# A change to a kernel

A Trainium2 kernel in raw Bass. Each change is traced through the code before it is run; then its result is given, and at the end why.

## The inputs

From the reference program:

~~~python
D_MODEL = 1024
BATCH = 1
SEQ = 512
DEPTH = 1
DEC_BATCH = 1
DEC_SEQ = 32
PAST_LEN = 1024
CHUNK = 64
N_META = 16
CONV_CH = 512
CONV_WIDTH = 31
SB_HEADS = 8
SB_HEAD_DIM = 64
SB_WIDTH = SB_HEADS * SB_HEAD_DIM
MIX_WIDTH = CONV_CH + SB_WIDTH
IN_WIDTH = 2 * CONV_CH + 3 * SB_WIDTH
Q_BLOCK = 128
N_GROUPS = 4
EXPERTS_PER_GROUP = 8
N_EXPERTS = N_GROUPS * EXPERTS_PER_GROUP
TOP_K = 2
D_EXPERT = 256
EPS = 1e-6
kernel_name = 'hymba_conformer_stickbreak_hmoe_stream'
_drawn_inputs = setup_inputs
def setup_inputs(seed: int = 0) -> dict:
    key = jax.random.key(seed)
    ks = jax.random.split(key, 24)
    f32 = jnp.float32
    nrm = lambda k, shape, s: jax.random.normal(k, shape, f32) * s
    return {
        'x_prompt': nrm(ks[0], (BATCH, SEQ, D_MODEL), 1.0),
        'x_sample': nrm(ks[1], (DEC_BATCH, DEC_SEQ, D_MODEL), 1.0),
        'cache_k': nrm(ks[2], (DEPTH, DEC_BATCH, PAST_LEN, SB_HEADS, SB_HEAD_DIM), 1.0),
        'cache_v': nrm(ks[3], (DEPTH, DEC_BATCH, PAST_LEN, SB_HEADS, SB_HEAD_DIM), 1.0),
        'cache_conv': nrm(ks[4], (DEPTH, DEC_BATCH, CONV_WIDTH - 1, CONV_CH), 0.5),
        'meta_tokens': nrm(ks[5], (N_META, D_MODEL), 1.0),
        'g_mix': 1.0 + nrm(ks[6], (DEPTH, D_MODEL), 0.02),
        'w_in': nrm(ks[7], (DEPTH, D_MODEL, IN_WIDTH), D_MODEL ** -0.5),
        'conv_w': nrm(ks[8], (DEPTH, CONV_WIDTH, CONV_CH), CONV_WIDTH ** -0.5),
        'conv_b': nrm(ks[9], (DEPTH, CONV_CH), 0.02),
        'conv_ln_g': 1.0 + nrm(ks[10], (DEPTH, CONV_CH), 0.02),
        'conv_ln_b': nrm(ks[11], (DEPTH, CONV_CH), 0.02),
        'g_sb': 1.0 + nrm(ks[12], (DEPTH, SB_WIDTH), 0.02),
        'w_out': nrm(ks[13], (DEPTH, MIX_WIDTH, D_MODEL), MIX_WIDTH ** -0.5),
        'g_ffn': 1.0 + nrm(ks[14], (DEPTH, D_MODEL), 0.02),
        'w_router_group': nrm(ks[15], (DEPTH, D_MODEL, N_GROUPS), D_MODEL ** -0.5),
        'b_router_group': nrm(ks[16], (DEPTH, N_GROUPS), 0.01),
        'w_router_expert': nrm(ks[17], (DEPTH, D_MODEL, N_EXPERTS), D_MODEL ** -0.5),
        'b_router_expert': nrm(ks[18], (DEPTH, N_EXPERTS), 0.01),
        'w_expert_in': nrm(ks[19], (DEPTH, N_EXPERTS, D_MODEL, 2 * D_EXPERT), D_MODEL ** -0.5),
        'w_expert_out': nrm(ks[20], (DEPTH, N_EXPERTS, D_EXPERT, D_MODEL), D_EXPERT ** -0.5),
        'g_final': 1.0 + nrm(ks[21], (D_MODEL,), 0.02),
    }
def setup_inputs(seed=0):
    import zlib
    import numpy as np
    out = dict(_drawn_inputs(seed))
    spreads = {}
    factors = {'conv_ln_b': 3.663,
     'g_ffn': 2.726,
     'b_router_group': 8.0,
     'b_router_expert': 4.091,
     'g_final': 2.749}
    for name, (base, spread) in spreads.items():
        noise = np.random.default_rng([zlib.crc32(name.encode()), seed]).standard_normal(out[name].shape)
        drawn = base * np.exp(spread * noise) if base else spread * noise
        out[name] = __import__('jax').numpy.asarray(drawn.astype(out[name].dtype))
    for name, factor in factors.items():
        out[name] = (out[name] * factor).astype(out[name].dtype)
    return out
~~~

## The kernel

This version passes the check below. Parts that the changes do not touch are left out, as marked.

~~~python
from contextlib import ExitStack
import concourse.bass as bass
from concourse import mybir
ALU = mybir.AluOpType
ACT = mybir.ActivationFunctionType
AX = mybir.AxisListType
F32 = mybir.dt.float32
F32R = mybir.dt.float32r
BF16 = mybir.dt.bfloat16
I32 = mybir.dt.int32
U32 = mybir.dt.uint32
P = 128
D = 1024
KD = D // P
CC = 512
NI = CC // P
HEADS, HD = 8, 64
META, SEQ, TS, PAST = 16, 512, 32, 1024
TP = META + SEQ
S0 = TP + 16
COLS = S0 + TS
HALF = COLS // 2
ROWS = [P, P, P, P, COLS - 4 * P]
NC = len(ROWS)
TAPS = 31
HIST = TAPS - 1
UW = HIST + TP + HIST + TS
US = HIST + TP
EPS = 1e-6
NEG = -1.0e30
ZCLAMP = 30.0
NG, EPG, NE, FE = 4, 8, 32, 256
TILE = 64
NTILE = COLS // TILE
BIGF = 65536.0
PAIRS = NE // 2
RING = 3
TAPS_EARLY = (13, 13, 13, 50)
TAPS_STEP = 2
LN_STEP = 24
LAG = 5
POOL_ADDS = (0,)
POOL_NORMS = (0, 1)
WSLOTS = 6
WARM = 12
HSLOTS = 3
MORE_TURNED, MORE_XT, MORE_GU, MORE_SIL, MORE_ACT, MORE_ACT_TURNED, MORE_ACT_T, MORE_ROWS, MORE_SCALED = range(1, 10)
MORE = MORE_SCALED
def build(nc, x_prompt, x_sample, cache_k, cache_v, cache_conv, meta, g_mix, w_in, conv_w, conv_b,
          ln_g, ln_b, g_sb, w_out, g_ffn, w_rg, b_rg, w_re, b_re, w_ei, w_eo, g_fin,
          y_p, y_s, nk_p, nv_p, ncv_p, nk_s, nv_s, ncv_s):
    with ExitStack() as ctx:
        def sb(name, shape, dt=F32):
            return ctx.enter_context(nc.sbuf_tensor(name, shape, dt))
        def sem(name):
            return ctx.enter_context(nc.semaphore(name))
        ps = ctx.enter_context(nc.psum_tensor("ps", [P, 8, 512], F32))
        x = sb("x", [P, NC, D])
        def sb_rounded(name, cols):
            with nc.sbuf_tensor(name, [P, cols], F32R) as t:
                return t
        low_r = sb_rounded("low_r", 4608)
        low = sb("low", [P, 14256])
        cw_r = sb_rounded("cw_r", 4608 + 1024 * HSLOTS)
        cw = sb("cw", [P, 8192])
        big_r = sb_rounded("big_r", 1024 * WSLOTS)
        big = sb("big", [P, 4 * 6144])
        lowf = low[:, :]
        ht = lowf[:, 0:4608].rearrange("p (k t) -> p k t", k=KD)
        qk = lowf[:, 4608:9216].rearrange("p (k t) -> p k t", k=KD)
        vflat = lowf[:, 9216:11776]
        v = vflat.rearrange("p (c n) -> p c n", c=NC)
        uflat = lowf[:, 11776:14256]
# ... lines 74 to 83 left out
        cwt = sb("cwt", [P, NI, TAPS])
        stat = sb("stat", [P, 48])
        stat_o = sb("stat_o", [P, NC * HEADS])
        nhalf = sb("nhalf", [P, 1])
# ... lines 88 to 95 left out
        def part(lo, n):
            return big[:, lo:lo + n]
        win = [part(s * 1024, 1024).rearrange("p (k n) -> p k n", k=KD) for s in range(WSLOTS)]
        wv = part(6144, 4096).rearrange("p (k n) -> p k n", k=KD)
# ... lines 100 to 125 left out
        osq = part(10752, NC * CC).rearrange("p (c n) -> p c n", c=NC)
        h2 = [vflat[:, 0:1024], uflat[:, 0:1024]]
        gff = uflat[:, 1024:2048]
        sq2 = vflat[:, 1024:2048]
        wrt = vflat[:, 2048:2048 + KD * (NG + NE)].rearrange("p (k n) -> p k n", k=KD)
# ... lines 131 to 139 left out
        GU_BANK = (2, 3, 7)
# ... lines 141 to 146 left out
        def late(lo, n):
            return cw[:, 3072 + lo:3072 + lo + n]
        def early(lo, n):
            return rest[:, 1672 + lo:1672 + lo + n]
# ... lines 151 to 185 left out
        h2_dram = nc.dram_tensor("h2_dram", (COLS, D), F32, kind="Internal").ap()
        tab_dram = nc.dram_tensor("tab_dram", (COLS * NE, 4), F32, kind="Internal").ap()
        y_dram = nc.dram_tensor("y_dram", (2 * COLS, D), F32, kind="Internal").ap()
# ... lines 189 to 202 left out
        dve_chain = sem("dve_chain")
        var_ready = sem("var_ready")
        rstd_ready = sem("rstd_ready")
# ... lines 206 to 252 left out
        res_done = sem("res_done")
        x2_ready = sem("x2_ready")
        ssq2_ready = sem("ssq2_ready")
        h2_ready = sem("h2_ready")
        h2_turned = sem("h2_turned")
        h2t_ready = sem("h2t_ready")
        logit_done = sem("logit_done")
        h2_stored = [sem(f"h2_stored{b}") for b in range(2)]
# ... lines 261 to 311 left out
        ROOTS_BEFORE = NC + 2 + NC
        N_CONST = 16
        EARLY_CONST = 9
# ... lines 315 to 334 left out
        NS = len(steps)
# ... lines 336 to 344 left out
        def pair_loop(eng, step, tail=0):
            for g in range(RING):
                step(g, g, 0)
            rounds = (PAIRS - tail) // RING
            with eng.Fori(1, rounds) as n:
                for s in range(RING):
                    step(n * RING + s, s, n)
            for g in range(rounds * RING, PAIRS):
                step(g, g % RING, g // RING)
        def peeled(g):
            return isinstance(g, int)
        def by_partition(t, k):
            return t.rearrange("p (q k) -> p k q", k=k)
        def each_further_tile(eng, tile, before=lambda: None):
            eng.wait_ge(ent_ready, 1)
            most = eng.value_load(cnt[0:1, NE:NE + 1], min_val=0, max_val=COLS)
# ... lines 361 to 372 left out
        def _(sp):
# ... lines 374 to 381 left out
            def load_x(c):
                lo = P * c - META
                sp.dma_start(x[:, c, :], xp[lo:lo + P]).then_inc(x_loaded[c], 16)
# ... lines 385 to 434 left out
            sp.dma_start(wrt[:, :, NG:], w_re[0].rearrange("(p k) n -> p k n", p=P)).then_inc(router_loaded, 16)
            sp.dma_start(gff, g_ffn[0:1].broadcast_to([P, D])).then_inc(router_loaded, 16)
            sp.dma_start(bias36[:, 0:NG], b_rg[0:1].broadcast_to([P, NG])).then_inc(router_loaded, 16)
            sp.dma_start(bias36[:, NG:], b_re[0:1].broadcast_to([P, NE])).then_inc(router_loaded, 16)
            def load_wi(g, s, half):
                q = 2 * s + half
                if not peeled(g) or g >= RING:
                    sp.wait_ge(gu_done, g - RING + 1)
                e = bass.ds(g * 2 + half, 1)
                sp.dma_start(wi[q], w_ei[0, e].rearrange("a (p k) n -> p (a k) n", p=P)).then_inc(wi_loaded[q], 16)
            def load_wo(g, s):
                if not peeled(g) or g >= RING:
                    sp.wait_ge(y_done, g - RING + 1)
                for half in range(2):
                    q = 2 * s + half
                    e = bass.ds(g * 2 + half, 1)
                    sp.dma_start(wo[q], w_eo[0, e].rearrange("a (p k) n -> p (a k) n", p=P)).then_inc(wo_loaded[q], 16)
            load_wi(0, 0, 0)
            load_wi(0, 0, 1)
            for c in range(NC):
                if c == 4:
                    sp.wait_ge(res_done, NC)
                    load_wi(2, 2, 0)
                sp.wait_ge(h2_ready, c + 1)
                sp.dma_start(h2_dram[P * c:P * c + ROWS[c], :], h2[c % 2][0:ROWS[c], :]).then_inc(h2_stored[c % 2], 16)
                if c == 0:
                    load_wo(0, 0)
# ... lines 462 to 465 left out
            sp.wait_ge(logit_done, NC)
            sp.wait_ge(h2_stored[0], 16 * 3)
            sp.wait_ge(gathered[0], 16)
            load_wi(2, 2, 1)
            sp.wait_ge(h2_stored[1], 16 * 2)
            sp.wait_ge(tab_ready, 2)
            load_wo(2, 2)
            def step(g, s):
                load_wi(g, s, 0)
                load_wi(g, s, 1)
                load_wo(g, s)
# ... lines 477 to 485 left out
            def more(n, e, t):
                sp.wait_ge(more_free, n + 1)
                sp.dma_start(more_tab, tab_dram[bass.ds(t * (TILE * NE), TILE * NE), :].rearrange(
                    "(s m) f -> s m f", m=NE)[:, bass.ds((e % 2) * PAIRS + e // 2, 1), :].rearrange(
                    "s m f -> s (m f)")).then_inc(more_loaded, 16)
                sp.dma_start(wi[0], w_ei[0, bass.ds(e, 1)].rearrange("a (p k) n -> p (a k) n", p=P)).then_inc(more_loaded, 16)
                sp.dma_start(wo[0], w_eo[0, bass.ds(e, 1)].rearrange("a (p k) n -> p (a k) n", p=P)).then_inc(more_loaded, 16)
# ... lines 493 to 502 left out
            for c in range(NC):
                if c in POOL_NORMS:
                    sp.wait_ge(yo2_ready, POOL_NORMS.index(c) + 1)
                else:
                    sp.wait_ge(yo_ready, c + 1 - sum(q < c for q in POOL_NORMS))
                if c == 0:
                    sp.dma_start(y_p[0, 0:P - META], yo[c][META:P, :]).then_inc(yo_stored, 16)
# ... lines 510 to 516 left out
        def _(pool):
            done = [0]
            def const(ins):
                done[0] += 1
                ins.then_inc(const_ready, 1)
            def settled():
                pool.wait_ge(const_ready, done[0])
# ... lines 524 to 535 left out
            def keep(t, op, mult, fill=0.0):
                const(pool.affine_select(out=t, in_=t, pattern=[[-mult, P]], compare_op=op, fill=fill,
                                         base=0, channel_multiplier=mult))
# ... lines 539 to 545 left out
            def root(t):
                roots[0] += 1
                pool.wait_ge(var_ready, roots[0])
                pool.tensor_tensor(t, t, nhalf[0:t.shape[0], :].broadcast_to(list(t.shape)), ALU.pow).then_inc(rstd_ready, 1)
            for c in range(NC):
                root(stat[0:ROWS[c], 24 + c:25 + c])
# ... lines 552 to 554 left out
            def lower(j):
                slot = win[j % WSLOTS]
                pool.wait_ge(w_hi_ready, j + 1)
                pool.tensor_tensor(w_lo[j % WSLOTS], slot, w_hi[j % HSLOTS].bitcast(F32), ALU.subtract).then_inc(w_lo_ready, 1)
# ... lines 559 to 613 left out
            pool.wait_ge(res_done, 1)
            def iota(out, pattern, base=0, by_partition=0):
                pool.iota(out, pattern, base=base, channel_multiplier=by_partition,
                          allow_small_or_imprecise_dtypes=True).then_inc(zero_ready, 1)
# ... lines 618 to 632 left out
            pool.wait_ge(tab_ready, 1)
            pool.wait_ge(h2_stored[0], 16 * 3)
            pool.wait_ge(h2_stored[1], 16 * 2)
            pool.wait_ge(zero_ready, EARLY_CONST + 3)
            def gather(g, s):
                if not peeled(g) or g >= RING:
                    pool.wait_ge(xg_turned, g - RING + 1)
                pool.tensor_copy(idx[s], tab[:, bass.ds(g, 1), 0:1].rearrange("p a f -> p (a f)")).then_inc(idx_ready, 1)
                pool.wait_ge(idx_ready, g + 1)
                pool.sem_inc(pool_passed, 1)
                pool.indirect_dma_start(
                    out=xg[s], out_offset=None, in_=h2_dram,
                    in_offset=bass.IndirectOffsetOnAxis(ap=idx[s].bitcast(U32), axis=0),
                    bounds_check=COLS - 1, oob_is_err=False).then_inc(gathered[s], 16)
            def gates(g, s):
                if not peeled(g) or g >= RING:
                    pool.wait_ge(yg_ready, g - RING + 1)
                if peeled(g) and g == 0:
                    pool.wait_ge(tab_ready, 2)
                pool.tensor_copy(gat[s], tab[:, bass.ds(g, 1), 2:3].rearrange("p a f -> p (a f)")).then_inc(gat_ready, 1)
            def scatter(g, s, n):
                if not peeled(g) or g >= RING:
                    pool.wait_ge(scattered[s], n * 16)
                pool.tensor_copy(oidx[s], tab[:, bass.ds(g, 1), 1:2].rearrange("p a f -> p (a f)")).then_inc(oidx_ready, 1)
                pool.wait_ge(oidx_ready, g + 1)
                pool.wait_ge(yg_ready, g + 1)
                pool.sem_inc(pool_passed, 1)
                pool.indirect_dma_start(
                    out=y_dram, out_offset=bass.IndirectOffsetOnAxis(ap=oidx[s].bitcast(U32), axis=0),
                    in_=yg[s], in_offset=None, bounds_check=2 * COLS - 1,
                    oob_is_err=False).then_inc(scattered[s], 16)
            def step(g, s, n):
                gather(g, s)
                gates(g - LAG + RING, (s - LAG) % RING)
                scatter(g - LAG, (s - LAG) % RING, n - 2 if s < LAG - RING else n - 1)
# ... lines 668 to 686 left out
            def more(n, e, t):
# ... lines 688 to 704 left out
                pool.sem_inc(more_free, 1)
            def table():
                pool.memset(fill, BIGF).then_inc(pool_chain, 1)
                pool.wait_ge(pool_chain, 3)
                pool.dma_start(tab_dram.rearrange("(p r) f -> p (r f)", p=P), fill).then_inc(tab_filled, 16)
                pool.wait_ge(tab_filled, 16)
                for k in range(2):
                    for c in range(NC):
                        w = ROWS[c]
                        pool.indirect_dma_start(
                            out=tab_dram, out_offset=bass.IndirectOffsetOnAxis(ap=adr[k][0:w, c:c + 1].bitcast(U32), axis=0),
                            in_=ent[k][0:w, c, :], in_offset=None, bounds_check=COLS * NE - 1,
                            oob_is_err=False).then_inc(tab_stored, 16)
                pool.wait_ge(tab_stored, 16 * 2 * NC)
                pool.sem_inc(more_free, 1)
            each_further_tile(pool, more, table)
            pool.sem_inc(experts_done, 1)
            def scale_out(c):
                pool.wait_ge(scaled, POOL_NORMS.index(c) + 1)
                pool.wait_ge(gfn_loaded, 16)
                pool.tensor_tensor(yo[c], yo[c], gfn, ALU.mult).then_inc(yo2_ready, 1)
# ... lines 726 to 736 left out
        def _(pe):
# ... lines 738 to 740 left out
            def turn_input(c):
                w = ROWS[c]
                pe.wait_ge(h_ready, c + 1)
                if c >= 2:
                    pe.wait_ge(ht_ready, c - 1)
                pt = ps[:, 2 * (c % 2):2 * (c % 2) + 2, :].rearrange("p b (k t) -> p (b k) t", t=P)
                for k in range(KD):
                    mm = pe.transpose(pt[:, k, 0:w], h1[c % 2][0:w, P * k:P * k + P], ident[0:w, 0:w])
                mm.then_inc(h_turned, 1)
# ... lines 750 to 879 left out
            def mean():
                pe.wait_ge(o_ready, max(ended[0], ended[1]))
                pe.wait_ge(ln_summed, NI - 1)
                for half in range(2):
                    mm = pe.matmul(ps[:, 6 + half, 0:HALF], nones[:, :], lnt[:, HALF * half:HALF * half + HALF],
                                   start=True, stop=True)
                mm.then_inc(mean_done, 1)
            def variance():
                pe.wait_ge(ln_summed, 2 * (NI - 1))
                for half in range(2):
                    mm = pe.matmul(ps[:, 6 + half, 0:HALF], nones[:, :], lnr[:, HALF * half:HALF * half + HALF],
                                   start=True, stop=True)
                mm.then_inc(var_done, 1)
# ... lines 893 to 922 left out
            pe.wait_ge(o_ready, 2 + HEADS)
            def project(c, ks, ns=range(2)):
                w = ROWS[c]
                if w < P:
                    for k in ks:
                        for n in ns:
                            mm = pe.matmul(ps[w * n:w * n + w, 4 + n, :], mixt[:, k, P * c:P * c + w],
                                           wout[:, k, 512 * n:512 * n + 512], start=k == 0, stop=k == KD - 1,
                                           skip_group_check=True)
                    mm.then_inc(res_done, 1)
                    return
                for n in ns:
                    for k in ks:
                        mm = pe.matmul(ps[0:w, 4 + 2 * (c % 2) + n, :], mixt[:, k, P * c:P * c + w],
                                       wout[:, k, 512 * n:512 * n + 512], start=k == 0, stop=k == KD - 1,
                                       skip_group_check=True)
                if ks.stop == KD and ns.stop == 2:
                    mm.then_inc(res_done, 1)
            project(0, range(NI))
# ... lines 942 to 952 left out
            def turn_h2(c):
                w = ROWS[c]
                pe.wait_ge(h2_ready, c + 1)
                if c >= 1:
                    pe.wait_ge(h2t_ready, c)
                else:
                    pe.wait_ge(co_ready, 2)
                pt = ps[:, 0:2, :].rearrange("p b (k t) -> p (b k) t", t=P)
                for k in range(KD):
                    mm = pe.transpose(pt[:, k, 0:w], h2[c % 2][0:w, P * k:P * k + P], ident[0:w, 0:w])
                mm.then_inc(h2_turned, 1)
            def logits(c):
                if c == 0:
                    pe.wait_ge(router_loaded, 16 * 5)
                    pe.wait_ge(mixb_ready, NC)
                if c >= 2:
                    pe.wait_ge(at_ready, c - 1)
                w = ROWS[c]
                pe.wait_ge(h2t_ready, c + 1)
                for k in range(KD):
                    mm = pe.matmul(ps[0:w, 2 + c % 2, 0:36], h2t[:, k, P * c:P * c + w], wrt[:, k, :],
                                   start=k == 0, stop=k == KD - 1, skip_group_check=True)
                mm.then_inc(logit_done, 1)
            def positions(c):
                w = ROWS[c]
                pe.wait_ge(picks_ready, c + 1)
                for a in range(c + 1):
                    r = ROWS[a]
                    mm = pe.matmul(ps[0:w, 2 + c % 2, 64:64 + NE], (tril if a == c else onesb)[0:r, 0:w],
                                   mb[0:r, NE * a:NE * a + NE], start=a == 0, stop=a == c, skip_group_check=True)
                mm.then_inc(pos_done, 1)
            def totals():
                pe.wait_ge(x2_ready, NC + 1)
                for c in range(NC):
                    w = ROWS[c]
                    mm = pe.matmul(ps[:, 5, 0:NE], onesb[0:w, :], mb[0:w, NE * c:NE * c + NE],
                                   start=c == 0, stop=c == NC - 1, skip_group_check=True)
                mm.then_inc(pos_done, 1)
            def table(c):
                w = ROWS[c]
                pe.wait_ge(places_ready, c + 1)
                pe.wait_ge(entries_ready, c + 1)
                if c == 0:
                    pe.wait_ge(x2_ready, 4)
                for half in range(2):
                    for k in range(2):
                        mm = pe.matmul(ps[TILE * half:TILE * half + TILE, 6, 0:2 * PAIRS], place[c][0:w, k, :],
                                       entry[c][0:w, k].rearrange("p f (g h) -> p h f g", h=2)[:, half],
                                       start=k == 0 and c == 0, stop=k == 1 and c == NC - 1, skip_group_check=True)
                if c == NC - 1:
                    mm.then_inc(tab_summed, 1)
            def gate_table():
                pe.wait_ge(gentry_ready, NC)
                for c in range(NC):
                    w = ROWS[c]
                    for half in range(2):
                        for k in range(2):
                            mm = pe.matmul(ps[TILE * half:TILE * half + TILE, 7, 0:PAIRS], place[c][0:w, k, :],
                                           gentry[c][0:w, k].rearrange("p (g h) -> p h g", h=2)[:, half],
                                           start=k == 0 and c == 0, stop=k == 1 and c == NC - 1, skip_group_check=True)
                mm.then_inc(gates_summed, 1)
            def busy(n):
                for _ in range(n):
                    pe.matmul(ps[:, 7, 0:P], ident[:, :], ident[:, :], start=True, stop=True)
            project(0, range(NI, KD))
            project(1, range(NI, KD))
            turn_h2(0)
            pe.wait_ge(x2_ready, 1)
            project(2, range(KD), range(1))
            logits(0)
            turn_h2(1)
            project(2, range(KD), range(1, 2))
            logits(1)
            pe.wait_ge(x2_ready, 2)
            project(3, range(KD), range(1))
            turn_h2(2)
            positions(0)
            project(3, range(KD), range(1, 2))
            positions(1)
            logits(2)
            pe.wait_ge(x2_ready, 3)
            project(4, range(KD))
            turn_h2(3)
            positions(2)
            logits(3)
            turn_h2(4)
            positions(3)
            logits(4)
            pe.wait_ge(x2_ready, 4)
            for c in range(3):
                table(c)
            busy(4)
            positions(4)
            totals()
            table(3)
            table(4)
            busy(WARM)
            gate_table()
            def turn(g, s, n):
                pe.wait_ge(gathered[s], n * 16 + 16)
                if not peeled(g) or g >= 1:
                    pe.wait_ge(xt_ready, g)
                for k in range(KD):
                    mm = pe.transpose(ps[:, k // 4, P * (k % 4):P * (k % 4) + P], xg[s][:, P * k:P * k + P], ident[:, :])
                mm.then_inc(xg_turned, 1)
            def gate_up(g, s, n):
                for half in range(2):
                    pe.wait_ge(wi_loaded[2 * s + half], n * 16 + 16)
                pe.wait_ge(xt_ready, g + 1)
                if peeled(g) and g == 2:
                    pe.wait_ge(tab_ready, 2)
                if not peeled(g) or g >= RING:
                    pe.wait_ge(act_ready, g - RING + 1)
                for k in range(KD):
                    for half in range(2):
                        mm = pe.matmul(ps[TILE * half:TILE * half + TILE, GU_BANK[s], :],
                                       xt[s][:, k, TILE * half:TILE * half + TILE], wi[2 * s + half][:, k, :],
                                       start=k == 0, stop=k == KD - 1, skip_group_check=True)
                mm.then_inc(gu_done, 1)
            def turn_act(g):
                pe.wait_ge(act_ready, g + 1)
                if not peeled(g) or g >= 1:
                    pe.wait_ge(act_t_ready, g)
                for k in range(2):
                    mm = pe.transpose(ps[:, 6, P * k:P * k + P], gact[:, P * k:P * k + P], ident[:, :])
                mm.then_inc(act_turned, 1)
# ... lines 1079 to 1094 left out
            def step(g, s, n):
                gate_up(g, s, n)
                if not (peeled(g) and g == PAIRS - 1):
                    turn(g + 1, (s + 1) % RING, n if s + 1 < RING else n + 1)
                turn_act(g)
                down(g, s, n)
# ... lines 1101 to 1130 left out
        def _(act):
            def square_sum(out, src, acc):
                return act.activation(out, src, ACT.Square, accum_out=acc)
            def sumsq_input(c):
                w = ROWS[c]
                act.wait_ge(x_loaded[c], 32 if c in (0, 4) else 16)
                if c >= 1:
                    act.wait_ge(ssq_ready, c)
                square_sum(sq1[0:w, :], x[0:w, c, :], stat[0:w, c:c + 1]).then_inc(ssq_ready, 1)
            def copy_v(c):
                w = ROWS[c]
                act.wait_ge(v_done, c + 1)
                if w == P:
                    act.copy(v[0:w, c, :], ps[0:w, 4 + c % 2, :]).then_inc(v_ready, 1)
                    return
                for n in range(2):
                    act.copy(v[0:w, c, CC // 2 * n:CC // 2 * n + CC // 2], ps[w * n:w * n + w, 4 + n, 0:CC // 2]).then_inc(v_ready, 1)
# ... lines 1148 to 1157 left out
            def upper(j):
                act.wait_ge(win_loaded[j % WSLOTS], 16 * (j // WSLOTS + 1))
                if j >= HSLOTS:
                    act.wait_ge(proj_done, j - HSLOTS + 1)
                act.copy(w_hi[j % HSLOTS], win[j % WSLOTS]).then_inc(w_hi_ready, 1)
# ... lines 1163 to 1187 left out
            def weights(s):
                st = steps[s]
                (r0, r1), n = st["rows"], st["n"]
                act.wait_ge(zr_ready, s + 1)
                if s >= 3:
                    act.wait_ge(av_done, s - 2)
                act.activation(wt[s % 3][r0:r1, 0:n], ps[r0:r1, s % 4, 0:n], ACT.Exp).then_inc(w_ready, 1)
# ... lines 1195 to 1228 left out
            def copy_h2t(c):
                w = ROWS[c]
                act.wait_ge(h2_turned, c + 1)
                act.copy(h2t[:, :, P * c:P * c + w],
                         ps[:, 0:2, :].rearrange("p b (k t) -> p (b k) t", t=P)[:, :, 0:w]).then_inc(h2t_ready, 1)
            def sumsq_x2(c):
                w = ROWS[c]
                act.wait_ge(x2_ready, c + 1)
                if c >= 1:
                    act.wait_ge(ssq2_ready, c)
                if w == P:
                    square_sum(sq2[0:w, :], x[0:w, c, :], stat[0:w, 8 + c:9 + c]).then_inc(ssq2_ready, 1)
                    return
                square_sum(sq2[0:w, 0:512], x[0:w, c, 0:512], stat[0:w, 8 + c:9 + c]).then_inc(ssq2_ready, 1)
                act.wait_ge(x2_ready, NC + 1)
                square_sum(sq2[0:w, 512:1024], x[0:w, c, 512:1024], stat[0:w, 45:46]).then_inc(ssq2_ready, 1)
            act.preload_act_table_set("natural_log_exp_and_others")
            sumsq_x2(0)
# ... lines 1247 to 1259 left out
            def silu(g, s):
                act.wait_ge(gu_done, g + 1)
                if not peeled(g) or g >= 1:
                    act.wait_ge(act_turned, g)
                act.activation(gact.rearrange("p (k q) -> p k q", k=2), by_partition(ps[:, GU_BANK[s], 0:FE], 2),
                               ACT.Silu).then_inc(sil_ready, 1)
            def gated_rows(g, s, n):
                act.wait_ge(y_done, g + 1)
                act.wait_ge(gat_ready, g + 1)
                if not peeled(g) or g >= RING:
                    act.wait_ge(scattered[s], n * 16)
                act.activation(yg[s].rearrange("p (m n) -> p m n", m=2), ps[:, 4:6, :],
                               ACT.Copy, scale=gat[s]).then_inc(yg_ready, 1)
            def step(g, s, n):
                silu(g, s)
                gated_rows(g, s, n)
            pair_loop(act, step, tail=1)
            def more(n, e, t):
                act.wait_ge(more_chain, n * MORE + MORE_GU)
                act.activation(gact[0:TILE, :].rearrange("p (k q) -> p k q", k=2), by_partition(ps[0:TILE, 2, 0:FE], 2),
                               ACT.Silu).then_inc(more_chain, 1)
                act.wait_ge(more_chain, n * MORE + MORE_ROWS)
                act.activation(yg[0][0:TILE].rearrange("p (m n) -> p m n", m=2), ps[0:TILE, 4:6, :], ACT.Copy,
                               scale=more_tab[:, 2:3]).then_inc(more_chain, 1)
            each_further_tile(act, more)
            for c in range(NC):
                w = ROWS[c]
                act.wait_ge(sum_ready, c + 1)
                if c >= 1:
                    act.wait_ge(ssq3_ready, c)
                square_sum(sq3[0:w, :], x[0:w, c, :], stat[0:w, 16 + c:17 + c]).then_inc(ssq3_ready, 1)
                if c - 1 in POOL_NORMS:
                    act.wait_ge(rstd_ready, ROOTS_BEFORE + c)
                    act.activation(yo[c - 1], x[:, c - 1, :], ACT.Copy, scale=stat[:, 39 + c:40 + c]).then_inc(scaled, 1)
        @block.vector
        def _(dve):
            chain = [0]
            rooted = [0]
            def halves(t):
                return t.rearrange("p (a t) -> p a t", a=2)
            def link(ins):
                chain[0] += 1
                ins.then_inc(dve_chain, 1)
                dve.wait_ge(dve_chain, chain[0])
            def rstd(dst, src, scale):
                dve.tensor_scalar(dst, src, scale, EPS, ALU.mult, ALU.add).then_inc(var_ready, 1)
                rooted[0] += 1
                dve.wait_ge(rstd_ready, rooted[0])
            def scale_input(c):
                w = ROWS[c]
                dve.wait_ge(ssq_ready, c + 1)
                rstd(stat[0:w, 24 + c:25 + c], stat[0:w, c:c + 1], 1.0 / D)
                if c >= 2:
                    dve.wait_ge(h_turned, c - 1)
                dve.tensor_scalar(h1[c % 2][0:w, :], x[0:w, c, :], stat[0:w, 24 + c:25 + c], None,
                                  ALU.mult).then_inc(h_ready, 1)
            def copy_ht(c):
                w = ROWS[c]
                dve.wait_ge(h_turned, c + 1)
                pt = ps[:, 2 * (c % 2):2 * (c % 2) + 2, :].rearrange("p b (k t) -> p (b k) t", t=P)
                dve.tensor_tensor(ht[:, :, P * c:P * c + w], pt[:, :, 0:w],
                                  vt[:, 0:KD].unsqueeze(2).broadcast_to([P, KD, w]), ALU.mult).then_inc(ht_ready, 1)
# ... lines 1322 to 1337 left out
            def tap(i, j):
                if j == 0:
                    link(dve.tensor_scalar(conv[:, i, :], u[:, i, 0:CW], cwt[:, i, 0:1], None, ALU.mult))
                else:
                    link(dve.scalar_tensor_tensor(conv[:, i, :], u[:, i, j:j + CW], cwt[:, i, j:j + 1],
                                                  conv[:, i, :], ALU.mult, ALU.add))
                if j == TAPS - 1:
                    for dst, src in ((yc[:, i, 0:TP], conv[:, i, 0:TP]), (yc[:, i, S0:COLS], conv[:, i, US:US + TS])):
                        dve.tensor_scalar(dst, src, vt[:, 8 + i:9 + i], None, ALU.add).then_inc(yc_ready, 1)
            CW = UW - HIST
            taps = [(i, j) for i in range(NI) for j in range(TAPS)]
# ... lines 1349 to 1359 left out
            def deviation(i):
                if i == 0:
                    dve.wait_ge(mean_done, 1)
                    dve.wait_ge(yc_ready, 2 * NI)
                dve.scalar_tensor_tensor(halves(yc[:, i, :]), ps[:, 6:8, 0:HALF], 1.0 / CC,
                                         halves(yc[:, i, :]), ALU.mult, ALU.add).then_inc(dev_ready, 1)
            def variances():
                dve.wait_ge(var_done, 1)
                dve.tensor_scalar(halves(lnv), ps[:, 6:8, 0:HALF], -1.0 / CC, EPS, ALU.mult, ALU.add).then_inc(lnv_ready, 1)
            def refine(j):
                if j == 0:
                    dve.wait_ge(lnr_done, 1)
                    dve.wait_ge(lnv_ready, 1)
                    link(dve.tensor_tensor(lnt, lnr, lnr, ALU.mult))
                elif j == 1:
                    link(dve.tensor_tensor(lnt, lnt, lnv, ALU.mult))
                elif j == 2:
                    link(dve.tensor_scalar(lnt, lnt, -0.5, 1.5, ALU.mult, ALU.add))
                else:
                    link(dve.tensor_tensor(lnr, lnr, lnt, ALU.mult))
                    dve.wait_ge(dev_ready, NI)
            def normed(i):
                dve.tensor_tensor(yc[:, i, :], yc[:, i, :], lnr, ALU.mult).then_inc(norm_ready, 1)
            def clamp(s):
                st = steps[s]
                (r0, r1), n = st["rows"], st["n"]
                dve.wait_ge(z_ready, s + 1)
                if s >= 3:
                    dve.wait_ge(el_ready, s - 2)
                dve.tensor_scalar(za[s % 3][r0:r1, 0:n], ps[r0:r1, s % 4, 0:n], ZCLAMP, None, ALU.min).then_inc(zc_ready, 1)
            def softplus(s):
                st = steps[s]
                (r0, r1), n = st["rows"], st["n"]
                dve.wait_ge(l_done, s + 1)
                if s >= 3:
                    dve.wait_ge(zr_ready, s - 2)
                    dve.wait_ge(cs_ready, sums[s - 3])
                dve.tensor_tensor(el[s % 3][r0:r1, 0:n], ps[r0:r1, s % 4, 0:n], za[s % 3][r0:r1, 0:n],
                                  ALU.max).then_inc(el_ready, 1)
            def unit_out(s):
                st = steps[s]
                if not st["last"]:
                    return
                dve.wait_ge(av_done, s + 1)
                o = ps[:, unit_bank(st["unit"]), :]
# ... lines 1405 to 1430 left out
            q = 0
            for lo, w, cc in ((0, P, slice(0, 4)), (0, 64, slice(4, 5))):
                k = cc.stop - cc.start
                link(dve.tensor_tensor(osq[0:w, cc, :], ot[0:w, cc, :], ot[0:w, cc, :], ALU.mult))
                st8 = stat_o[0:w, q:q + k * HEADS]
                link(dve.tensor_reduce(st8, osq[0:w, cc, :].rearrange("p c (h d) -> p (c h) d", d=HD), AX.X, ALU.add))
                rstd(st8, st8, 1.0 / HD)
                o4 = ot[0:w, cc, :].rearrange("p c (h d) -> p (c h) d", d=HD)
                ins = dve.tensor_tensor(o4, o4, st8.unsqueeze(2).broadcast_to([w, k * HEADS, HD]), ALU.mult)
                q += k * HEADS
                if q < NC * HEADS:
                    link(ins)
                else:
                    ins.then_inc(onorm_ready, 1)
            for c in range(NC):
                w = ROWS[c]
                dve.wait_ge(o_turned, c + 1)
                dve.tensor_tensor(mixt[:, NI:2 * NI, P * c:P * c + w],
                                  ps[:, 2 + c % 2, :].rearrange("p (i t) -> p i t", i=NI)[:, :, 0:w],
                                  vt[:, 20:24].unsqueeze(2).broadcast_to([P, NI, w]), ALU.mult).then_inc(mixb_ready, 1)
            def wide(t, n):
                return t.unsqueeze(2).broadcast_to([P, NC, n])
            def c3(t):
                return t.rearrange("p (c n) -> p c n", c=NC)
            def residual(c):
                w = ROWS[c]
                dve.wait_ge(res_done, c + 1)
                if w == P:
                    dve.tensor_tensor(x[0:w, c, :].rearrange("p (a n) -> p a n", a=2), x[0:w, c, :].rearrange("p (a n) -> p a n", a=2),
                                      ps[0:w, 4 + 2 * (c % 2):6 + 2 * (c % 2), :], ALU.add).then_inc(x2_ready, 1)
                else:
                    for n in range(2):
                        cols = slice(512 * n, 512 * n + 512)
                        dve.tensor_tensor(x[0:w, c, cols], x[0:w, c, cols], ps[w * n:w * n + w, 4 + n, :], ALU.add).then_inc(x2_ready, 1)
            def normed_h2(c):
                w = ROWS[c]
                dve.wait_ge(ssq2_ready, c + 1)
                if w == P:
                    rstd(stat[0:w, 32 + c:33 + c], stat[0:w, 8 + c:9 + c], 1.0 / D)
                else:
                    link(dve.tensor_scalar(stat[0:w, 8 + c:9 + c], stat[0:w, 8 + c:9 + c], 1.0 / D, EPS, ALU.mult, ALU.add))
                    dve.wait_ge(ssq2_ready, c + 2)
                    dve.scalar_tensor_tensor(stat[0:w, 32 + c:33 + c], stat[0:w, 45:46], 1.0 / D, stat[0:w, 8 + c:9 + c],
                                             ALU.mult, ALU.add).then_inc(var_ready, 1)
                    rooted[0] += 1
                    dve.wait_ge(rstd_ready, rooted[0])
                if c >= 2:
                    dve.wait_ge(h2_turned, c - 1)
                    dve.wait_ge(h2_stored[c % 2], 16 * (c // 2))
                dve.scalar_tensor_tensor(h2[c % 2][0:w, :].rearrange("p (k q) -> p k q", k=KD), by_partition(x[0:w, c, :], KD),
                                         stat[0:w, 32 + c:33 + c], by_partition(gff[0:w, :], KD),
                                         ALU.mult, ALU.mult).then_inc(h2_ready, 1)
            def choose(c):
                w = ROWS[c]
                lgg, lge = lg[0:w, c, 0:NG], lg[0:w, c, NG:NG + NE]
                dve.wait_ge(logit_done, c + 1)
                link(dve.tensor_tensor(lg[0:w, c, :], ps[0:w, 2 + c % 2, 0:36], bias36[0:w, :], ALU.add))
                link(dve.tensor_reduce(gmax[0:w, c:c + 1], lgg, AX.X, ALU.max))
                link(dve.scalar_tensor_tensor(gscore[0:w], lgg, gmax[0:w, c:c + 1], fall4[0:w], ALU.is_equal, ALU.mult))
                link(dve.tensor_reduce(gfirst[0:w], gscore[0:w], AX.X, ALU.max))
                link(dve.tensor_scalar(gother[0:w], gscore[0:w], gfirst[0:w], 1.0, ALU.is_equal, ALU.subtract))
                le3 = lge.rearrange("p (g e) -> p g e", g=NG)
                link(dve.scalar_tensor_tensor(le3, gother[0:w].unsqueeze(2).broadcast_to([w, NG, EPG]), -NEG, le3,
                                              ALU.mult, ALU.add))
                link(dve.max(top8[0:w, c, :], lge))
                link(dve.max_index(at8[0:w, :], top8[0:w, c, :], lge))
                link(dve.tensor_scalar(picked[0:w, :], at8[0:w, 0:2], beyond[0:w, c:c + 1], None, ALU.add))
                link(dve.tensor_tensor(pick[c][0:w], io32[0:w].unsqueeze(1).broadcast_to([w, 2, NE]),
                                       picked[0:w].unsqueeze(2).broadcast_to([w, 2, NE]), ALU.is_equal))
                dve.tensor_tensor(mb[0:w, NE * c:NE * c + NE], pick[c][0:w, 0, :], pick[c][0:w, 1, :], ALU.add).then_inc(picks_ready, 1)
            def place_at(c):
                w = ROWS[c]
                dve.wait_ge(pos_done, c + 1)
                pos = ps[0:w, 2 + c % 2, 64:64 + NE]
                if c < 2:
                    for k in range(2):
                        link(dve.tensor_tensor(few32[0:w], pos, pick[c][0:w, k, :], ALU.mult))
                        ins = dve.tensor_reduce(at[0:w, c, k:k + 1], few32[0:w], AX.X, ALU.add)
                        if k == 0:
                            link(ins)
                else:
                    t = tmp[0:w, 0:2 * NE].rearrange("p (k e) -> p k e", k=2)
                    link(dve.tensor_tensor(t, pos.unsqueeze(1).broadcast_to([w, 2, NE]), pick[c][0:w], ALU.mult))
                    ins = dve.tensor_reduce(at[0:w, c, :], t, AX.X, ALU.add)
                ins.then_inc(at_ready, 1)
                dve.wait_ge(at_ready, c + 1)
            def places(c):
                w = ROWS[c]
                dve.tensor_tensor(place[c][0:w], iotile[0:w].unsqueeze(1).broadcast_to([w, 2, TILE]),
                                  at[0:w, c, :].unsqueeze(2).broadcast_to([w, 2, TILE]), ALU.is_equal).then_inc(places_ready, 1)
            def entries(c):
                w = ROWS[c]
                dve.tensor_tensor(entry[c][0:w], pick[c][0:w].unsqueeze(2).broadcast_to([w, 2, 2, NE]),
                                  low2[0:w, c].unsqueeze(3).broadcast_to([w, 2, 2, NE]), ALU.mult).then_inc(entries_ready, 1)
            dve.wait_ge(router_loaded, 16 * 5)
            residual(0)
            dve.wait_ge(zero_ready, EARLY_CONST)
            link(dve.tensor_scalar(beyond, colid, float(TP), BIGF, ALU.is_ge, ALU.mult))
            link(dve.scalar_tensor_tensor(beyond, colid, float(S0), beyond, ALU.is_lt, ALU.mult))
            link(dve.tensor_scalar(low2.rearrange("p c k f -> p c (k f)"), wide(colid, 4), -BIGF, None, ALU.add))
            link(dve.tensor_scalar(low2[:, :, 1, 1], low2[:, :, 1, 1], float(COLS), None, ALU.add))
            normed_h2(0)
            residual(1)
            normed_h2(1)
            residual(2)
            normed_h2(2)
            choose(0)
            choose(1)
            place_at(0)
            place_at(1)
            residual(3)
            normed_h2(3)
            choose(2)
            residual(4)
            place_at(2)
            for c in range(2):
                places(c)
                entries(c)
            normed_h2(4)
            places(2)
            entries(2)
            choose(3)
            choose(4)
            place_at(3)
            places(3)
            entries(3)
            entries(4)
            place_at(4)
            places(4)
            dve.tensor_tensor(c3(gex), lg[:, :, 0:NG], wide(gmax, NG), ALU.subtract).then_inc(gsub_ready, 1)
            m1, m2 = top8[:, :, 0], top8[:, :, 1]
            gsum, esum, t0, e2, pg, p1, p2 = (sm[:, 5 * k:5 * k + 5] for k in range(7))
            g12 = sm[:, 40:40 + 2 * NC].rearrange("p (c k) -> p c k", c=NC)
            dve.tensor_tensor(e2, m2, m1, ALU.subtract).then_inc(gsub_ready, 1)
            dve.tensor_tensor(c3(ex), lg[:, :, NG:NG + NE], m1.unsqueeze(2).broadcast_to([P, NC, NE]), ALU.subtract).then_inc(gsub_ready, 1)
            dve.wait_ge(tab_summed, 1)
            sums2 = ps[:, 6, 0:2 * PAIRS].rearrange("p (f g) -> p g f", f=2)
            dve.tensor_scalar(tab[:, :, 0:2], sums2, BIGF, None, ALU.add).then_inc(tab_ready, 1)
            dve.wait_ge(gexp_ready, 2)
            link(dve.tensor_reduce(gsum, c3(gex), AX.X, ALU.add))
            link(dve.reciprocal(pg, gsum))
            dve.wait_ge(eexp_ready, 1)
            link(dve.tensor_reduce(esum, c3(ex), AX.X, ALU.add))
            link(dve.reciprocal(p1, esum))
            link(dve.tensor_tensor(p2, e2, p1, ALU.mult))
            link(dve.tensor_tensor(t0, p1, p2, ALU.add))
            link(dve.reciprocal(t0, t0))
            link(dve.tensor_tensor(t0, t0, pg, ALU.mult))
            link(dve.tensor_tensor(g12[:, :, 0], p1, t0, ALU.mult))
            link(dve.tensor_tensor(g12[:, :, 1], p2, t0, ALU.mult))
            for c in range(NC):
# ... lines 1582 to 1584 left out
            def further_tiles():
                dve.wait_ge(zero_ready, EARLY_CONST + 3)
                for k in range(2):
                    link(dve.tensor_copy(ent[k][:, :, 0], colid))
                    link(dve.tensor_scalar(ent[k][:, :, 1], colid, float(COLS * k), None, ALU.add))
                    link(dve.tensor_copy(ent[k][:, :, 2], g12[:, :, k]))
                t5 = tmp.rearrange("p (c k e) -> p c k e", c=NC, k=2)
# ... lines 1592 to 1602 left out
            def gates_in():
                dve.wait_ge(gates_summed, 1)
                dve.tensor_copy(tab[:, :, 2:3], ps[:, 7, 0:PAIRS].unsqueeze(2)).then_inc(tab_ready, 1)
            def copy_xt(g, s):
                dve.wait_ge(xg_turned, g + 1)
                if not peeled(g) or g >= RING:
                    dve.wait_ge(gu_done, g - RING + 1)
                dve.tensor_copy(xt[s], ps[:, 0:2, :].rearrange("p b (k t) -> p (b k) t", t=P)).then_inc(xt_ready, 1)
            def gate_times_up(g, s):
                dve.wait_ge(sil_ready, g + 1)
                ga = gact.rearrange("p (k q) -> p k q", k=2)
                dve.tensor_tensor(ga, ga, by_partition(ps[:, GU_BANK[s], FE:2 * FE], 2), ALU.mult).then_inc(act_ready, 1)
            def copy_act_t(g):
                dve.wait_ge(act_turned, g + 1)
                if not peeled(g) or g >= 1:
                    dve.wait_ge(y_done, g)
                dve.tensor_copy(gact_t, ps[:, 6, 0:2 * P].rearrange("p (k t) -> p k t", k=2)).then_inc(act_t_ready, 1)
            def step(g, s, n):
                gate_times_up(g, s)
                copy_act_t(g)
                if not (peeled(g) and g == PAIRS - 1):
                    copy_xt(g + 1, (s + 1) % RING)
# ... lines 1625 to 1628 left out
            def more(n, e, t):
                dve.wait_ge(more_chain, n * MORE + MORE_TURNED)
                dve.tensor_copy(xt[0][:, :, 0:TILE], ps[:, 0:2, :].rearrange("p b (k t) -> p (b k) t", t=P)[:, :, 0:TILE]).then_inc(more_chain, 1)
                dve.wait_ge(more_chain, n * MORE + MORE_SIL)
                ga = gact[0:TILE, :].rearrange("p (k q) -> p k q", k=2)
                dve.tensor_tensor(ga, ga, by_partition(ps[0:TILE, 2, FE:2 * FE], 2), ALU.mult).then_inc(more_chain, 1)
                dve.wait_ge(more_chain, n * MORE + MORE_ACT_TURNED)
                dve.tensor_copy(gact_t[:, :, 0:TILE], ps[:, 6, 0:2 * P].rearrange("p (k t) -> p k t", k=2)[:, :, 0:TILE]).then_inc(more_chain, 1)
            each_further_tile(dve, more)
            def add_experts(c):
                w = ROWS[c]
                if c in POOL_ADDS:
                    dve.wait_ge(y01_ready, POOL_ADDS.index(c) + 1)
                else:
                    dve.wait_ge(y_loaded[c], 32 if c < 4 else 64)
                    link(dve.tensor_tensor(y0[c][0:w, :], y0[c][0:w, :], y1[c][0:w, :], ALU.add))
                dve.tensor_tensor(x[0:w, c, :], x[0:w, c, :], y0[c][0:w, :], ALU.add).then_inc(sum_ready, 1)
            def mean_square(c):
                w = ROWS[c]
                dve.wait_ge(ssq3_ready, c + 1)
                dve.tensor_scalar(stat[0:w, 40 + c:41 + c], stat[0:w, 16 + c:17 + c], 1.0 / D, EPS, ALU.mult, ALU.add).then_inc(var_ready, 1)
                rooted[0] += 1
            def norm_out(c):
                w = ROWS[c]
                if c in POOL_NORMS:
                    return
                dve.wait_ge(rstd_ready, before + c + 1)
                dve.scalar_tensor_tensor(yo[c][0:w, :], x[0:w, c, :], stat[0:w, 40 + c:41 + c], gfn[0:w, :],
                                         ALU.mult, ALU.mult).then_inc(yo_ready, 1)
# ... lines 1658 to 1667 left out
_INS = ['x_prompt', 'x_sample', 'cache_k', 'cache_v', 'cache_conv', 'meta_tokens', 'g_mix', 'w_in',
        'conv_w', 'conv_b', 'conv_ln_g', 'conv_ln_b', 'g_sb', 'w_out', 'g_ffn', 'w_router_group',
        'b_router_group', 'w_router_expert', 'b_router_expert', 'w_expert_in', 'w_expert_out', 'g_final']
_OUTS = [(1, SEQ, D), (1, TS, D), (1, 1, TP, HEADS, HD), (1, 1, TP, HEADS, HD), (1, 1, HIST, CC),
         (1, 1, TS, HEADS, HD), (1, 1, TS, HEADS, HD), (1, 1, HIST, CC)]
def kernel(**inputs):
# ... lines 1674 to 1679 left out
    for name in _INS:
        a = _np.ascontiguousarray(inputs[name])
        arrays[f"in_{name}"] = a
        args.append(nc.dram_tensor(f"in_{name}", a.shape, _mybir.dt.from_np(a.dtype), kind="ExternalInput").ap())
    for i, shape in enumerate(_OUTS):
        args.append(nc.dram_tensor(f"out_{i}", shape, _mybir.dt.float32, kind="ExternalOutput").ap())
# ... lines 1686 to 1689 left out
~~~

## The check

Each version is built for the chip and then run in the instruction-level simulator with its race detector on. The run must end, and the outputs must be finite and agree with the reference within bounds. A version can fail by a data race, a semaphore race, a deadlock, NaN or inf, wrong values, a read of memory that it has not written, or a refusal by the build. The simulator fills memory that was never written with NaN and refuses most reads of bytes that still belong to an earlier tile. The race detector takes semaphore waits and drains, with what follows from them, as order. Queue order serves between TensorE's matmuls and transposes, except in the row-tile case below; on another engine it does not order a compute instruction's write after an earlier compute instruction's read, whatever the distance. It also counts as data races, when nothing orders them, two engines on one PSUM bank and 32-partition quadrant, reads included; two matmuls from different row tiles of one tiling mode into one bank and quadrant; and two Pool instructions in which different Q7 cores both read or both write the same 16 partitions, the cores being counted from each operand's start partition. A wait on an engine's compute instruction covers its earlier compute instructions. Most reads of SBUF or PSUM bytes last written under another tensor's name are refused, padding included.

## Change 1, to the kernel above

~~~diff
--- before.py
+++ after.py
@@ -39,8 +39,8 @@
 TAPS_STEP = 2
 LN_STEP = 24
 LAG = 5
-POOL_ADDS = (0,)
-POOL_NORMS = (0, 1)
+POOL_ADDS = ()
+POOL_NORMS = ()
 WSLOTS = 6
 WARM = 12
 HSLOTS = 3
@@ -1034,14 +1034,15 @@
             project(4, range(KD))
             turn_h2(3)
             positions(2)
+            pe.wait_ge(x2_ready, 4)
+            busy(6)
             logits(3)
             turn_h2(4)
+            logits(4)
+            for c in range(2):
+                table(c)
             positions(3)
-            logits(4)
-            pe.wait_ge(x2_ready, 4)
-            for c in range(3):
-                table(c)
-            busy(4)
+            table(2)
             positions(4)
             totals()
             table(3)
@@ -1464,22 +1465,27 @@
                         dve.tensor_tensor(x[0:w, c, cols], x[0:w, c, cols], ps[w * n:w * n + w, 4 + n, :], ALU.add).then_inc(x2_ready, 1)
             def normed_h2(c):
                 w = ROWS[c]
+                h = h2[c % 2][0:w, :]
+                if c >= 2:
+                    dve.wait_ge(h2_turned, c - 1)
+                    dve.wait_ge(h2_stored[c % 2], 16 * (c // 2))
+                def times_gain(ks):
+                    return dve.tensor_tensor(h.rearrange("p (k q) -> p k q", k=KD)[:, ks], by_partition(x[0:w, c, :], KD)[:, ks],
+                                             by_partition(gff[0:w, :], KD)[:, ks], ALU.mult)
+                dve.wait_ge(x2_ready, c + 1 if w == P else NC + 1)
+                link(times_gain(slice(0, KD // 2)))
                 dve.wait_ge(ssq2_ready, c + 1)
                 if w == P:
-                    rstd(stat[0:w, 32 + c:33 + c], stat[0:w, 8 + c:9 + c], 1.0 / D)
+                    dve.tensor_scalar(stat[0:w, 32 + c:33 + c], stat[0:w, 8 + c:9 + c], 1.0 / D, EPS, ALU.mult, ALU.add).then_inc(var_ready, 1)
                 else:
                     link(dve.tensor_scalar(stat[0:w, 8 + c:9 + c], stat[0:w, 8 + c:9 + c], 1.0 / D, EPS, ALU.mult, ALU.add))
                     dve.wait_ge(ssq2_ready, c + 2)
                     dve.scalar_tensor_tensor(stat[0:w, 32 + c:33 + c], stat[0:w, 45:46], 1.0 / D, stat[0:w, 8 + c:9 + c],
                                              ALU.mult, ALU.add).then_inc(var_ready, 1)
-                    rooted[0] += 1
-                    dve.wait_ge(rstd_ready, rooted[0])
-                if c >= 2:
-                    dve.wait_ge(h2_turned, c - 1)
-                    dve.wait_ge(h2_stored[c % 2], 16 * (c // 2))
-                dve.scalar_tensor_tensor(h2[c % 2][0:w, :].rearrange("p (k q) -> p k q", k=KD), by_partition(x[0:w, c, :], KD),
-                                         stat[0:w, 32 + c:33 + c], by_partition(gff[0:w, :], KD),
-                                         ALU.mult, ALU.mult).then_inc(h2_ready, 1)
+                link(times_gain(slice(KD // 2, KD)))
+                rooted[0] += 1
+                dve.wait_ge(rstd_ready, rooted[0])
+                dve.tensor_scalar(h, h, stat[0:w, 32 + c:33 + c], None, ALU.mult).then_inc(h2_ready, 1)
             def choose(c):
                 w = ROWS[c]
                 lgg, lge = lg[0:w, c, 0:NG], lg[0:w, c, NG:NG + NE]
@@ -1537,18 +1543,16 @@
             choose(0)
             choose(1)
             place_at(0)
+            residual(3)
             place_at(1)
-            residual(3)
             normed_h2(3)
             choose(2)
             residual(4)
+            normed_h2(4)
             place_at(2)
-            for c in range(2):
+            for c in range(3):
                 places(c)
                 entries(c)
-            normed_h2(4)
-            places(2)
-            entries(2)
             choose(3)
             choose(4)
             place_at(3)
~~~

### Trace

1. The diff in order, without judgement.
   - `POOL_ADDS`, `POOL_NORMS` become empty. Touched: `y01_ready`, `yo2_ready`, `scaled`, `yo_ready`, `y0[0]`, `y1[0]`, `yo[0..1]`.
   - PE: `wait_ge(x2_ready, 4)` and `busy(6)` (bank 7) go before `logits(3)`. `logits(4)` (bank 2) and `table(0..1)` (bank 6) go before `positions(3)` (bank 3). `table(2)` follows it, and `busy(4)` is gone.
   - DVE `normed_h2`: two linked half products x*gff go into `h2[c % 2]`, then an in-place scale by `stat[32+c]`. The turned/stored waits move to the front, and an `x2_ready` wait is added.
   - DVE order: `residual(3)` before `place_at(1)`, `normed_h2(4)` before `place_at(2)`, then `places/entries` 0..2 in one loop.

2. Empty tuples, SP side. The output loop takes the else branch: `yo_ready >= c + 1 - 0`, so 1..5. `norm_out(c)` no longer returns early for c = 0, 1, so it gives 5 increments. The counts match.

3. Empty tuples, the adds. `add_experts(0)` waits `y_loaded[0] >= 32`, links y0+y1, then adds to x and increments `sum_ready`. ACT's `c - 1 in POOL_NORMS` is false, so nothing increments or needs `scaled`. `norm_out(0)` waits `before + 1` roots. `ROOTS_BEFORE` is 5+2+5 = 12, and `normed_h2` still adds one to `rooted[0]` per chunk, so 12 holds.

4. Does DVE read `gfn` after it has landed? The printed wait is Pool's in `scale_out`. DVE already reads `gfn` for c = 2..4; any wait of its own would be in the tail left out, as are Pool's loops over the two tuples and the layout of `yo`. No printed line shows a fault there; this stays a residual risk.

5. `normed_h2`, full chunk, c = 0. `x2_ready >= 1` is met by `residual(0)` only, so x[0] is complete before the read. `gff` is covered by `router_loaded >= 80` ahead of `residual(0)`. Half one writes h columns 0:512 (k 0..3), half two 512:1024. `by_partition(...)[:, ks]` gives [w, 4, 128] with steps 1 and 8, the same shape on all three operands, all SBUF fp32 starting at partition 0. This is legal for VectorE, and the starts share a quadrant.

6. Is the in-place scale ordered after both halves? The Trainium skill's VectorE page warns that a same-engine read after write needs a semaphore, because DRAIN is not a fence. Each half is inside `link`, which waits on `dve_chain`. The scalar `stat[32+c]` is written by DVE, rooted by Pool after `var_ready`, and read after `rstd_ready >= rooted[0]`. `rooted[0]` is raised just before that wait, so the value is the right one. Exact in-place access keeps element positions the same. Closed.

7. The first write of h2 is now earlier than `ssq2_ready`. Who still holds the bytes?
   - c = 0: vflat 0:1024 held v. `residual(0)` waits `res_done >= 1`, which is a PE completion after every value matmul. `sq2` is vflat 1024:2048, disjoint.
   - c = 1: uflat 0:1024 held u. The DVE taps reading it are linked.
   - Stores of v or u by DMA are ordered in lines left out ahead of the router loads, so nothing printed decides them.
   - c = 2: `h2_turned >= 1`, `h2_stored[0] >= 16`. c = 3: 2 and 16. c = 4: 3 and 32. All these precede the first product.

8. Chunk 4: `x2_ready >= 6`. Residuals give 4 + 2 = 6, and `residual(4)` precedes `normed_h2(4)`, so this is met. `ssq2_ready >= 5`, then 6, come from ACT's two halves. The in-place `stat[8+c]` write is linked before its reader. ACT and DVE both only read x there. The products finish by their links long before `add_experts` writes x.

9. Does `normed_h2(4)` before `place_at(2)` close a cycle? It needs `h2_turned >= 3` (`turn_h2(2)`, before `positions(0)` on PE), the SP store of chunk 2 (before SP's `res_done` wait at c == 4), ACT sums that need x2 = 6, and a Pool root. ACT's order there is partly left out, but even with `copy_h2t(3)` first it needs only `turn_h2(3)`, which needs `h2_ready >= 4` and `h2t_ready >= 3`, both earlier. None of these needs `at_ready` 3. No cycle in the printed lines.

10. PE against DVE in the middle.
    - `positions(0)` needs picks 1 and `positions(1)` needs picks 2; DVE reaches both before `place_at(0)`.
    - `residual(3)` needs `res_done` 4, given by the second half of `project(3)` ahead of `positions(1)`. `place_at(1)` then needs `pos_done` 2.
    - `project(4)` needs x2 = 3. `turn_h2(3)` needs h2_ready 4. `choose(2)` needs `logit_done` 3, before both. `residual(4)` needs `res_done` 5, before `positions(2)`.
    - `logits(3)` needs `at_ready` 2. `turn_h2(4)` needs h2_ready 5. `logits(4)` needs `at_ready` 3 from `place_at(2)`, which needs `pos_done` 3 from `positions(2)`, already issued.
    - `table(0)`, `table(1)` need places and entries 1, 2, issued by DVE before `choose(3)`. `positions(3)` needs picks 4, whose `logit_done` 4 is earlier. `table(2)` needs places 3, `positions(4)` picks 5, `totals` x2 6. All advance.

11. PSUM banks. Can `busy(6)` meet DVE in bank 7? `residual(3)` reads banks 6 and 7, and `x2_ready >= 4` precedes `busy(6)` and all tables. Can `logits(4)` in bank 2 meet a reader? The last readers are `choose(2)` and `place_at(2)`, covered by `at_ready >= 3`. `choose(3)` reads bank 3 while PE writes 0, 1, 2 or 6. `positions(3)` writes bank 3 after picks 4, while `choose(4)` reads bank 2. `positions(4)` writes bank 2 after picks 5, while `place_at(3)` reads bank 3. `turn_h2(4)` waits `h2t_ready` 4 for banks 0 and 1.

12. Accumulation in bank 6: the start is only at c == 0, k == 0 per half, and the halves are in different quadrants. `positions(3)` between `table(1)` and `table(2)` starts in bank 3, so its `first_mm` cannot clear bank 6, since the Trainium skill's PSUM page limits the zero region to one bank. `positions` overwriting the bits of bank 3 after `logits(3)` has stopped loses nothing.

13. DVE scratch. `place_at(1)` uses `few32` after `place_at(0)`'s `at_ready` wait. The one loop over places/entries 0..2 reads `at`, `pick`, `low2`, all settled, and writes distinct tiles, still after `residual(4)`. Rounding moves from (x*rstd)*g to (x*g)*rstd, about 1e-7 relative. A flipped expert pick is unlikely.

14. Forecast: a pass. The riskiest new access is the early product into `h2[c % 2]`, closed by the front waits on `h2_turned` and `h2_stored` and by `link`. Next is `logits(4)` in bank 2, closed by `at_ready >= 3`. What remains is the unseen tail around `gfn`, `yo` and the Pool loops.

Verdict before the run: it passes the check (chance of passing: 85 in 100).

### Result

The version passed the check. It also gave the right result on a Trainium2 chip.

## Why change 1 passed

A near version failed with a data race:

~~~text
RaceCondition: Single-core race (core 0)
READ(x) without proper synchronization with prior op WRITE(x) which is DVE instruction #307, but this READ is only synchronized with DVE instructions through #305.
Prior Instruction I-4892 : DVE TensorTensor wait:S[res_done]>=2 out=[dt.float32@x_set+1024:[[5120, 128], [1, 1024]]] in=[dt.float32@x_set+1024:[[5120, 128], [1, 1024]], dt.float32@ps_set+3072:[[4096, 128], [1, 1024]]] op=AluOpType.add  update:S[x2_ready]++1
[cut]
~~~

From that version to this one:

~~~diff
--- before.py
+++ after.py
@@ -1473,4 +1473,5 @@
                     return dve.tensor_tensor(h.rearrange("p (k q) -> p k q", k=KD)[:, ks], by_partition(x[0:w, c, :], KD)[:, ks],
                                              by_partition(gff[0:w, :], KD)[:, ks], ALU.mult)
+                dve.wait_ge(x2_ready, c + 1 if w == P else NC + 1)
                 link(times_gain(slice(0, KD // 2)))
                 dve.wait_ge(ssq2_ready, c + 1)
~~~

The easiest place to break is the early read of x. In the kernel before the change, `normed_h2(c)` read x only after `dve.wait_ge(ssq2_ready, c + 1)`. ACT raises that count after its own wait on `x2_ready`, so DVE's residual write was ordered before DVE's read.

The change puts `link(times_gain(slice(0, KD // 2)))` ahead of that wait. The link orders only what follows the product. The new line `dve.wait_ge(x2_ready, c + 1 if w == P else NC + 1)` restores the order: 1 to 4 for full chunks, 6 for chunk 4.

The near version lacks exactly this line. Its message names the write of `residual(1)`: `res_done` >= 2, x offset 1024, update of `x2_ready`, DVE #307, with the reader synchronised only through #305. The reader is cut off; likely it is `times_gain` of chunk 1, which directly follows `residual(1)`. Chunk 0 escapes because four linked operations stand between `residual(0)` and `normed_h2(0)`.

The deciding rule is in the message, and the Trainium skill's VectorE page agrees: DRAIN does not make a same-engine read after write safe. The near version on a chip: not run. The passing version was right on the chip.

The trace in hindsight. The forecast was right. Steps 5 and 8 decided it by quoting the `x2_ready` waits, 1 for chunk 0 and 6 for chunk 4. Step 5 worked only chunk 0, where linked operations already order the residual; chunk 1, where the wait alone holds, was not run by hand. Step 14 ranked the write into `h2[c % 2]` highest, not the read of x. Steps 4, 7 and 9 leaned in part on left-out lines: the `gfn` wait, the stores of v and u, and ACT's order. The pass settles these doubts for the check, and the chip run gave the right values, as it did for the reordered rounding of step 13.

To carry over. When a DVE read is moved ahead of a cross-engine wait, check whether that wait also ordered the read after DVE's own earlier write. Test a chunk whose write directly precedes the read, not just the first chunk.
